# A change to a kernel

A Trainium2 kernel in raw Bass. Each change is traced through the code before it is run; then its result is given, and at the end why.

## The inputs

From the reference program:

~~~python
D_MODEL = 1024
BATCH = 1
SEQ = 256
DEPTH = 2
N_Q_HEADS = 8
N_KV_HEADS = 2
HEAD_DIM = 128
Q_GROUP = N_Q_HEADS // N_KV_HEADS
ATTN_WIDTH = N_Q_HEADS * HEAD_DIM
KV_WIDTH = N_KV_HEADS * HEAD_DIM
ROPE_AXIS_DIM = HEAD_DIM // 2
ROPE_THETA = 10000.0
GRID_W = 64
Q_BLOCK = 128
LRU_WIDTH = D_MODEL
LRU_BLOCKS = 8
LRU_BLOCK_W = LRU_WIDTH // LRU_BLOCKS
CONV_WIDTH = 4
CONV_PAD_LEFT = 2
CONV_PAD_RIGHT = 1
LRU_C = 8.0
N_BRANCHES = 2
IN_WIDTH = ATTN_WIDTH + 2 * KV_WIDTH + 2 * LRU_WIDTH + N_BRANCHES * D_MODEL
D_FF = 2816
N_EXPERTS = 8
TOP_K = 2
EXPERT_FF = 3584
N_DENSE = (DEPTH + 1) // 2
N_MOE = DEPTH // 2
N_MOD = 6
NORM_EPS = 1e-6
MEM_LEN = 256
MLA_HEADS = 6
MLA_NOPE = 64
MLA_ROPE = 32
MLA_V = 64
MLA_Q_RANK = 256
MLA_KV_RANK = 128
DIFF_HEADS = 6
DIFF_HD = 32
MOBA_HEADS = 4
MOBA_HD = 64
MOBA_BLOCK = 256
MOBA_TOPK = 3
MOBA_Q_CHUNK = 32
CROSS_HEADS = 4
CROSS_HD = D_MODEL // CROSS_HEADS
D_FF_2 = 4 * D_MODEL
EPS = 1e-6
NEG = -1e30
C_Q = MLA_Q_RANK
def setup_inputs(seed=0):
    out = dict(first_inputs(seed))
    for name, value in second_inputs(seed + 1).items():
        if name != "x":
            out[name + "_2"] = value
    return out
def setup_inputs(seed=0):
    import zlib
    import numpy as np
    out = dict(_drawn_inputs(seed))
    spreads = {}
    factors = {'q_norm_gain': 7.28,
     'k_norm_gain': 8.0,
     'lru_b_a': 8.0,
     'lru_b_x': 7.102,
     'router_b': 5.774,
     'attn_norm_2': 3.421,
     'mla_q_norm_2': 8.0,
     'mla_kv_norm_2': 8.0,
     'diff_lambda_q1_2': 3.888,
     'diff_lambda_k1_2': 8.0,
     'diff_sub_norm_2': 5.497,
     'cross_norm_2': 8.0,
     'mem_norm_2': 8.0,
     'final_norm_2': 2.878}
    for name, (base, spread) in spreads.items():
        noise = np.random.default_rng([zlib.crc32(name.encode()), seed]).standard_normal(out[name].shape)
        drawn = base * np.exp(spread * noise) if base else spread * noise
        out[name] = __import__('jax').numpy.asarray(drawn.astype(out[name].dtype))
    for name, factor in factors.items():
        out[name] = (out[name] * factor).astype(out[name].dtype)
    return out
~~~

## The kernel

This version passes the check below. Parts that the changes do not touch are left out, as marked.

~~~python
from contextlib import ExitStack
import math
import numpy as np
import concourse.bass as bass
from concourse import mybir
F32 = mybir.dt.float32
F32R = mybir.dt.float32r
I32 = mybir.dt.int32
ACT = mybir.ActivationFunctionType
ALU = mybir.AluOpType
X = mybir.AxisListType.X
P = 128
T = 256
TT = T // P
D = 1024
# ... lines 16 to 24 left out
FF, EXPERTS, EFF = 2816, 8, 3584
FT, EFT = FF // P, EFF // P
TOP_K = 2
HALF_LINE = 16
EXTRA = TOP_K * T // (P + 1)
TURNS = EXPERTS + EXTRA
# ... lines 31 to 104 left out
    (name, c), half = MIX_ITEMS[n // 2], n % 2
# ... lines 106 to 127 left out
    for p, (what, g, half) in enumerate(pieces):
# ... lines 129 to 140 left out
    cut = events.index(("piece", 3 * 2 * GROUPS - 5, "up", GROUPS - 1, 1)) + 1
# ... lines 142 to 162 left out
        self.value, self.who, self.nth, self.bank, self.rotation = {}, {}, {}, {}, []
# ... lines 164 to 301 left out
        for half in range(2):
# ... lines 303 to 337 left out
        self.value[key] = len(self.value) + 1
# ... lines 339 to 344 left out
class Stream:
    def __init__(self):
# ... lines 347 to 391 left out
        for l in range(L):
# ... lines 393 to 410 left out
            for g in range(FF2 // 512):
                self.add(("w1", l, g), ("mlp", l, 2 * g + 1))
                self.add(("w2", l, g), ("mlp_down", l, 2 * g + 1))
        self.first_half, self.slot, self.ready, self.before = [], [], [], []
# ... lines 415 to 417 left out
        for n, key in enumerate(self.items):
# ... lines 419 to 430 left out
            else:
                mlp = key[0] in ("w1", "w2")
# ... lines 433 to 448 left out
        for half in range(2):
# ... lines 450 to 457 left out
    grid_w, theta, half = 64, 10000.0, HD // 4
# ... lines 459 to 465 left out
    half = ROPE // 2
    f = np.float32
    return np.power(f(10000.0), -np.arange(half, dtype=f) / f(half)).astype(f).reshape(1, half)
def program(nc, I, out):
    plan, stream = Tiles(), Stream()
    with ExitStack() as ctx:
        sems = {}
        def sem(name):
            if name not in sems:
                sems[name] = ctx.enter_context(nc.semaphore(name))
            return sems[name]
        arena_cols = 32720
        arena = ctx.enter_context(nc.sbuf_tensor("arena", [P, arena_cols], F32))
        ring_offset = nc.sbuf_base
        arena_offset = ring_offset - 4 * arena_cols
        assert arena_cols % (4 * HALF_LINE) == HALF_LINE
        ring_mem = ctx.enter_context(nc.sbuf_tensor("ring", [P, RING_A, SLOT], F32))
# ... lines 483 to 488 stand in the diff
            def cut(self, *shape):
                n = int(np.prod(shape))
                v = arena[:, self.pos:self.pos + n]
                self.pos += n
                assert self.pos <= self.end, "the arena is full"
                if len(shape) == 1:
                    return v
                names = "abcd"[:len(shape)]
                return v.rearrange(f"p ({' '.join(names)}) -> p {' '.join(names)}",
                                   **dict(zip(names, shape)))
# ... lines 499 to 503 left out
        ident = everything.cut(P)
# ... lines 505 to 537 left out
        gx_at = one.pos
# ... lines 539 to 566 left out
        hT_hi, hT_lo = rounded("hT_hi", sg_at + 2048 + 3 * HALF_LINE, KD, T), rounded("hT_lo", TT * D, KD, T)
        merged_hi, merged_lo = rounded("merged_hi", sg_at + 2048 + 3 * HALF_LINE, KD, T), rounded("merged_lo", TT * D, KD, T)
        attn_hi, attn_lo = rounded("attn_hi", lru_at + SLOT + KD * T, KD, T), rounded("attn_lo", qT_at, KD, T)
        lru_hi = rounded("lru_hi", lru_at + SLOT, KD, T)
# ... lines 571 to 582 stand in the diff
        slot_index = expert.cut(P)
        y_at = expert.pos
        y_slots = expert.cut(D)
        weighted = Region(y_at, TT * P).cut(TT, P)
        y_hi_at = expert.pos
        expert.cut(512)
        route_at = expert.pos
# ... lines 590 to 592 left out
        y_hi, y_lo = rounded("y_hi", y_hi_at, 512), rounded("y_lo", y_at, 2, 512)
        last_y_hi = rounded("last_y_hi", route_at, 2, 512)
# ... lines 595 to 598 left out
                                            offset=ring_offset)
        late_rest = rounded("late_rest", late_at, 2, SLOT)
        xg_hi, xg_lo = rounded("xg_hi", TT * D, KD, P), rounded("xg_lo", TT * D + KD * P, KD, P)
# ... lines 602 to 608 stand in the diff
        place = Region(small_at + 22, 24).cut(TT, TURNS + 1)
        rsm_at = Region(small_at + 46, 114)
        lg, eq, cum, w1, w2, top = (rsm_at.cut(TT, EXPERTS) for _ in range(6))
        gap = rsm_at.cut(EXPERTS)
        more = rsm_at.cut(EXTRA).bitcast(I32)
        expert_of = rsm_at.cut(EXTRA).bitcast(I32)
# ... lines 615 to 620 stand in the diff
        mask = two.cut(TT, T)
        dist = two.cut(TT, T)
        rope2 = two.cut(2, TT, ROPE // 2)
# ... lines 624 to 670 left out
        posk_i, posq_i = setup2.cut(T).bitcast(I32), setup2.cut(TT).bitcast(I32)
# ... lines 672 to 704 left out
        value = plan.value
        ready = [sem(f"slot{h // 2}_{h % 2}_landed") for h in range(2 * RING_B)]
        pe_done = sem("pe_done")
# ... lines 708 to 796 left out
        def extra_turns(eng):
            eng.wait_ge(sem("extra_turns_known"), 1)
# ... lines 799 to 856 left out
        def piece(l, n):
            kind, j = steps_mlp[n]
            item = ("w1" if kind == "in" else "w2", l, j // 2)
# ... lines 860 to 877 left out
        def _(sp):
            for t in range(TT):
                sp.dma_start(x[:, t], I["x"][0, t * P:(t + 1) * P, :]).then_inc(sem(f"x_landed_{t}"), 16)
            def load(n):
                if stream.items[n][0] == "hold":
                    return
                if stream.before[n]:
                    sp.wait_ge(pe_done, max(value[stream.last_read[b]] for b in stream.before[n]))
                for dst, src in source(stream.items[n]):
                    sp.dma_start(dst, src).then_inc(ready[stream.first_half[n]], 16)
            for n in range(stream.before_experts):
                load(n)
            per_turn = 3 * GROUPS
            slot_per_turn = 16 * per_turn // RING_B
            def load_turn(turn, expert, first):
                for i in range(per_turn):
                    n = stream.before_experts + i
                    s = stream.slot[n]
# ... lines 896 to 901 stand in the diff
                        sp.wait_ge(sem("lru_dir_done"), 2 * L)
                        sp.wait_ge(sem("xn_ready"), 3 * 2 * L)
                    what, g = expert_slots()[i]
                    dst, src = expert_source(what, expert, g, slot_mem(s))
                    sp.dma_start(dst, src).then_inc(ready[2 * s], 16)
            def skip_turn(e):
                for n in range(stream.before_experts + per_turn - RING_B, stream.before_experts + per_turn):
                    s = stream.slot[n]
                    sp.wait_ge(ready[2 * s], (stream.ready[n] - slot_per_turn) + e * slot_per_turn)
                    sp.sem_inc(ready[2 * s], slot_per_turn)
            load_turn(0, 0, True)
            with sp.Fori(1, EXPERTS) as e:
                load_turn(e, e, False)
            extra = extra_turns(sp)
            with sp.Fori(EXPERTS, TURNS) as e:
                with sp.If(extra - e > -EXPERTS):
                    load_turn(e, expert_of_turn(sp, e), False)
                with sp.Else():
                    skip_turn(e)
            sp.wait_ge(pe_done, value["moe_up", TURNS - 1, GROUPS - 1])
            sp.dma_start(gain_row, I["final_gain"].rearrange("(o n) -> o n", o=1).partition_broadcast(P))\
                .then_inc(sem("final_gain_landed"), 16)
            for n in range(stream.before_experts + TURNS * per_turn, len(stream.items)):
                load(n)
            for t in range(TT):
                sp.wait_ge(sem("out_ready"), t + 1)
                sp.dma_start(out[0, t * P:(t + 1) * P, :], x[:, t]).then_inc(sem("out_stored"), 16)
            sp.wait_ge(sem("out_stored"), 16 * TT)
        @block.gpsimd
        def _(pool):
            chain = [0]
            def link(ins):
                chain[0] += 1
                ins.then_inc(sem("pool_chain"), 1)
                pool.wait_ge(sem("pool_chain"), chain[0])
            def load(dst, src, name):
                pool.dma_start(dst, src).then_inc(sem(name), 16)
            def wide(row):
                return row.rearrange("(o n) -> o n", o=1).partition_broadcast(P)
            link(pool.memset(ident, 0.0))
# ... lines 942 to 945 left out
            pool.affine_select(out=ident, in_=ident, compare_op=ALU.not_equal, fill=1.0, base=0,
                               pattern=[[-1, P]], channel_multiplier=1).then_inc(sem("constants"), 1)
            for i, name in enumerate(("rope_cos", "rope_sin")):
                load(rope1[:, i], I[name].rearrange("(t p) f -> p t f", p=P), "rope1_landed")
            for l in range(L):
                if l:
                    pool.wait_ge(sem("x_part_ready"), 4 * 2)
                load(gains1[:, 0], wide(I["q_norm_gain"][l]), "gains_landed")
# ... lines 954 to 959 stand in the diff
            pool.iota(slot_index.bitcast(I32), pattern=[[1, P]], base=0, channel_multiplier=0)\
                .then_inc(sem("route_constants"), 1)
            pool.memset(all_ones, 1.0).then_inc(sem("route_constants"), 1)
# ... lines 963 to 968 stand in the diff
            load(posk_i, I["positions_2"].partition_broadcast(P), "setup2_landed")
            for t in range(TT):
                load(posq_i[:, t:t + 1], I["positions_2"][:, t * P:(t + 1) * P].rearrange("o p -> p o"),
                     "setup2_landed")
            load(inv_freq, I["inv_freq"].partition_broadcast(P), "setup2_landed")
            for l in range(L):
                for i, name in enumerate(("diff_lambda_q1_2", "diff_lambda_k1_2",
                                          "diff_lambda_q2_2", "diff_lambda_k2_2")):
                    load(lams[:, l, i], wide(I[name][l]), "setup2_landed")
            link(pool.memset(mask, 0.0))
            for t in range(TT):
                pool.affine_select(out=mask[:, t], in_=mask[:, t], compare_op=ALU.is_ge, fill=NEG,
# ... lines 981 to 983 left out
            for t in range(TT):
                pool.affine_select(out=dist[:, t], in_=dist[:, t], compare_op=ALU.is_ge, fill=1e33,
# ... lines 986 to 988 left out
            load(gain_row2, wide(I["final_norm_2"]), "final_norm_landed")
        @block.tensor
        def _(pe):
            freed_seen = {}
            def open_bank(key):
                n = plan.bank[key]
                if n >= 4:
                    before = plan.rotation[n - 4]
                    who, nth = plan.who[before], plan.nth[before]
                    if freed_seen.get(who, 0) < nth:
                        pe.wait_ge(emptied[who], nth)
                        freed_seen[who] = nth
                return bank(key)
            def done(mm):
                mm.then_inc(pe_done, 1)
# ... lines 1004 to 1016 left out
            def keep_busy(b, n):
                for _ in range(n):
                    pe.matmul(b[:, 0:P], ident, ident, start=True, stop=True)
            def turn(name, l, src, sem_name, before):
                for t in range(TT):
                    for j in range(4):
                        if t == 0:
                            b = open_bank((name, l, j))
# ... lines 1025 to 1030 left out
                        for i in range(2):
                            k = 2 * j + i
                            mm = pe.transpose(b[:, i * T + t * P:i * T + (t + 1) * P],
                                              src[:, t, k * P:(k + 1) * P], ident)
# ... lines 1035 to 1042 left out
            def project_T(name, l, key, act, tiles, first=0, n=512, ready=None):
                w = wcols(key, n)
                for j in range(tiles):
                    b = open_bank((name, l, first + j))
# ... lines 1047 to 1297 left out
            pe.wait_ge(sem("rows_landed"), 16 * L * 14)
# ... lines 1299 to 1302 left out
            for l in range(L):
# ... lines 1304 to 1361 left out
                keep_busy(open_bank(("tr2", l, 0)), 8)
                turn("tr2", l, xn if l == 0 else xn_moe, "xn_ready", 3 * (2 * l + 1))
# ... lines 1364 to 1372 left out
                if l == 0:
                    for n, (kind, j) in enumerate(steps_ffn):
                        pe.wait_ge(sem("rest_ready"), 2 * n + 2)
                        parts = [(0, 0), (0, 1), (1, 0)]
                        if kind == "in":
                            b = open_bank(("ffn", j))
# ... lines 1379 to 1414 left out
            b = open_bank(("rt",))
            for t in range(TT):
                for k in range(KD):
                    mm = pe.matmul(b[:, t * EXPERTS:(t + 1) * EXPERTS], hT[:, k, t * P:(t + 1) * P], rw[:, k, :],
# ... lines 1419 to 1423 left out
            b = open_bank(("pos",))
            pe.matmul(b[:, 0:EXPERTS], before_me, chosen[:, 0], start=True, stop=True)
            pe.matmul(b[:, EXPERTS:2 * EXPERTS], before_me, chosen[:, 1], start=True, stop=False)
            pe.matmul(b[:, EXPERTS:2 * EXPERTS], all_ones, chosen[:, 0], start=False, stop=True)
            pe.matmul(b[:, 2 * EXPERTS:3 * EXPERTS], all_ones, chosen[:, 0], start=True, stop=False)
            done(pe.matmul(b[:, 2 * EXPERTS:3 * EXPERTS], all_ones, chosen[:, 1], start=False, stop=True))
            base_acc = acc_uses[0]
            def open_at(key_of, e):
                before = plan.rotation[plan.bank[key_of(1)] - 4]
                who = plan.who[before]
                pe.wait_ge(emptied[who], (plan.nth[before] - turn_empties[who]) + e * turn_empties[who])
                return bank(key_of(1))
            def scatter(b, t, c, y_part):
# ... lines 1437 to 1445 stand in the diff
                            mm = pe.matmul(b[:, i * P:(i + 1) * P], xn_moe[:, t, k * P:(k + 1) * P],
                                           to_slots[:, t], start=(t == 0), stop=(t == 1))
                    done(mm)
            def expert_part(events, e, back=0):
# ... lines 1450 to 1483 left out
                for kind, *at in events:
                    if kind == "piece":
# ... lines 1486 to 1488 left out
                        else:
                            if half == 0:
                                b = open_at(lambda i: ("moe_" + what, i, g), e)
                            project(b, p, g)
                    elif kind == "scatter":
# ... lines 1494 to 1497 left out
                        for t in range(TT):
                            scatter(open_at(lambda i: ("scatter", i, c, t), e), t, c, y_hi[:, :])
                    elif kind == "turn":
                        g = at[0]
                        pe.wait_ge(emptied["dve"], nth_at(lambda i: ("moe_up", i, g), e, back))
                        for m in range(4):
                            mm = pe.transpose(acc(1, 1)[:, m * P:(m + 1) * P], hidden_moe[:, m * P:(m + 1) * P], ident)
                        done(mm)
                    else:
                        pe.wait_ge(sem("weighted_ready"), 1 + e)
                        for t in range(TT):
# ... lines 1509 to 1516 stand in the diff
                pe.wait_ge(pe_done, (value["moe_up", 0, GROUPS - 1] - turn_steps) + e * turn_steps)
# ... lines 1518 to 1524 stand in the diff
            expert_part(moe_head, 0)
            over_turns(pe, expert_turn, skipped)
            keep_busy(open_bank(("last_scatter", 0)), 7)
            pe.wait_ge(pe_done, value["moe_up", TURNS - 1, GROUPS - 1])
            pe.sem_inc(pe_done, 2)
            expert_part(moe_tail, TURNS, 1)
            freed_seen["dve"] = plan.nth["moe_up", TURNS - 1, 0]
            freed_seen["act"] = plan.nth["moe_gate", TURNS - 1, 0]
            keep_busy(open_bank(("last_scatter", 0)), 8)
            pe.wait_ge(sem("to_tokens_hot_ready"), 1 + TURNS)
            for i in range(2 * TT):
                if i < 2:
                    pe.wait_ge(sem("y_split_ready"), 2 * TURNS + i + 1)
                scatter(open_bank(("last_scatter", i)), i // 2, i % 2, last_y_hi[:, i % 2])
            pe.wait_ge(acc_emptied, base_acc + 1 + TURNS)
            acc_uses[0] += TURNS + 1
            for l in range(L):
                if l == 0:
                    keep_busy(open_bank(("tr3", l, 0)), 20)
                turn("tr3", l, xn2, "xn2_ready", 3 * 3 * l)
# ... lines 1545 to 1553 left out
                b = open_bank(("mv", l))
# ... lines 1555 to 1560 left out
                turn("trm", l, mem_nat, "mem_normed", 0)
                pe.wait_ge(sem("latents_normed"), l + 1)
                for j in range(2):
                    b = open_bank(("trc", l, j))
                    for i in range(2 - j):
                        k = 2 * j + i
                        for t in range(TT):
                            mm = pe.transpose(b[:, i * T + t * P:i * T + (t + 1) * P],
                                              cqn[:, t, k * P:(k + 1) * P], ident)
# ... lines 1570 to 1574 left out
                for t in range(TT):
                    for c in range(2):
                        b = open_bank(("uq", l, t, c))
# ... lines 1578 to 1581 left out
                for t in range(TT):
                    for c in range(2):
                        b = open_bank(("ukv", l, t, c))
# ... lines 1585 to 1591 left out
                for j in range(6):
                    b = open_bank(("tra", l, j))
                    src = qh if j < 3 else ka
                    for i in range(2):
                        for t in range(TT):
                            mm = pe.transpose(b[0:QKD, i * T + t * P:i * T + (t + 1) * P],
                                              src[:, t, 2 * (j % 3) + i, :], ident)
# ... lines 1599 to 1693 left out
        def _(act):
            chain = [0]
            taken = [0]
            def link(ins):
                chain[0] += 1
                ins.then_inc(sem("act_chain"), 1)
                act.wait_ge(sem("act_chain"), chain[0])
# ... lines 1701 to 1807 left out
            def load(dst, src, name):
                act.dma_start(dst, src).then_inc(sem(name), 16)
# ... lines 1810 to 1845 left out
            for l in range(L):
# ... lines 1847 to 1943 left out
                def round_merged(j):
                    act.wait_ge(sem("merged_part"), 4 * l + j + 1)
                    f(merged_hi[:, 2 * j:2 * j + 2], hT[:, 2 * j:2 * j + 2], ACT.Copy)\
# ... lines 1947 to 1952 stand in the diff
                lru_gates(0)
                act.wait_ge(sem("xc_ready"), KD * (l + 1))
                if l == 0:
# ... lines 1956 to 2008 left out
                def round_weights(n):
                    items, halves = ffn_piece(n)
                    act.wait_ge(pe_done, ffn_value(n - 2) if n >= 2 else value["wo", 0, TT - 1] if n else value["yl", 0, 3])
# ... lines 2012 to 2056 left out
                act.wait_ge(sem("y_gated"), (c + 1) + e * 2)
# ... lines 2058 to 2105 left out
            def expert_turn(e):
                round_weights_of(0, e)
                evict_tokens(bank(("gather", 1, 0)), step_at(lambda i: ("gather", i, 0), e))
                act.wait_ge(emptied["act"], nth_at(lambda i: ("gather", i, 0), e))
                round_tokens(0)
                round_weights_of(1, e)
                act.wait_ge(emptied["dve"], nth_at(lambda i: ("gather", i, 1), e))
# ... lines 2113 to 2133 left out
            act.wait_ge(emptied["act"], plan.nth["first_gather", 0])
            round_tokens(0)
            act.wait_ge(emptied["dve"], plan.nth["first_gather", 1])
# ... lines 2137 to 2291 left out
        def _(dve):
            chain = [0]
            taken = [0]
            def link(ins):
                chain[0] += 1
                ins.then_inc(sem("dve_chain"), 1)
                dve.wait_ge(sem("dve_chain"), chain[0])
# ... lines 2299 to 2302 left out
            def tt(o, a, b, op):
                return dve.tensor_tensor(o, a, b, op)
            def ts(o, a, s1, op0, s2=None, op1=None):
                return dve.tensor_scalar(o, a, s1, s2, op0) if op1 is None else dve.tensor_scalar(o, a, s1, s2, op0, op1)
            def stt(o, a, s, b, op0, op1):
                return dve.scalar_tensor_tensor(out=o, in0=a, scalar=s, in1=b, op0=op0, op1=op1)
# ... lines 2309 to 2313 left out
            def norm_tile(t, src, dst, name):
                inverse_deviation(t)
                for a, z in ((0, D),) if t == 0 else ((0, 512), (512, D)):
                    ts(dst[:, t, a:z], src[:, t, a:z], rstd[:, t:t + 1], ALU.mult).then_inc(sem(name), 1)
# ... lines 2318 to 2448 left out
            def rest_2(l, n):
                at, raw, rest, hi = piece_2(l, n)
                dve.wait_ge(sem("rounded_2"), N_2 * l + n + 1)
                tt(rest, raw, hi.bitcast(F32), ALU.subtract).then_inc(sem("rest_ready_2"), 1)
# ... lines 2453 to 2463 left out
            def rest_of_heads(l, name, nth, a, z):
                dve.wait_ge(sem(name + "_rounded"), nth)
                tt(hT_lo[:, a:z], oT[:, a:z], oT_hi[:, a:z].bitcast(F32), ALU.subtract).then_inc(sem(name + "_split"), 1)
# ... lines 2467 to 2505 left out
            for l in range(L):
# ... lines 2507 to 2510 left out
                def rest_of_piece(n):
                    at, raw, rest, hi = mix_piece(l, n)
                    dve.wait_ge(sem("mix_rounded"), MIX_PIECES * l + n + 1)
                    tt(rest, raw, hi.bitcast(F32), ALU.subtract).then_inc(sem("mix_rest_ready"), 1)
                def rest_of_h(j):
                    dve.wait_ge(sem("hT_mix_rounded"), 4 * l + j + 1)
                    tt(hT_lo[:, 2 * j:2 * j + 2], hT[:, 2 * j:2 * j + 2], hT_hi[:, 2 * j:2 * j + 2].bitcast(F32),
                       ALU.subtract).then_inc(sem("hT_split_mix_ready"), 1)
# ... lines 2519 to 2535 left out
                if l == 0:
# ... lines 2537 to 2546 left out
                    ts(spc, q, -8.0, ALU.mult).then_inc(sem("softplus_ready"), 1)
                rest_of_piece(4)
                rest_of_piece(5)
                def lru(d):
                    dve.wait_ge(sem("decay_ready"), 2 * l + d + 1)
                    stt(rg, rg, 1.0, tg, ALU.add, ALU.mult).then_inc(sem("one_minus_a2"), 1)
# ... lines 2553 to 2612 left out
                            dve.wait_ge(sem("dve_chain"), chain[0] - KD + k + 1 if tap == 2 else chain[0] - KD + k + 1)
# ... lines 2614 to 2671 left out
                def rest_of_weights(n):
                    items, halves = ffn_piece(n)
                    for half in range(2):
                        dve.wait_ge(sem("rounded_ready"), 2 * n + half + 1)
                        tt(ffn_piece_part(n, 1, half, False), halves[half],
                           ffn_piece_part(n, 0, half, True), ALU.subtract).then_inc(sem("rest_ready"), 1)
                def rest_of_hidden(j):
                    dve.wait_ge(sem("ffn_hidden_rounded"), j + 1)
                    tt(hidden_split_ffn[:, 1, j % 4], hg[:, j % 4], hidden_split_ffn[:, 0, j % 4].bitcast(F32),
                       ALU.subtract).then_inc(sem("ffn_hidden_split_ready"), 1)
                if l == 0:
                    rest_of_weights(0)
                add_and_norm(BY_HALF, lambda t, c: value["wo", l, t] if c else value["wo_first", l, 1],
                             gb[:, 0], tmp1, xn if l == 0 else xn_moe, "xn_ready")
# ... lines 2686 to 2688 left out
                else:
                    for j in (1, 3):
                        b = full(dve, ("tr2", l, j))
                        for i in range(2):
                            k = 2 * j + i
                            ins = ts(hT[:, k], b[:, i * T:(i + 1) * T], scale[:, k:k + 1], ALU.mult,
                                     shift[:, k:k + 1], ALU.add)
                        empty(ins, ("tr2", l, j))
                        for n in (j - 1, j):
                            dve.wait_ge(sem("ffn_hT_rounded"), n + 1)
                            tt(hT_lo[:, 2 * n:2 * n + 2], hT[:, 2 * n:2 * n + 2],
                               hT_hi_ffn[:, 2 * n:2 * n + 2].bitcast(F32), ALU.subtract)\
# ... lines 2701 to 2720 left out
            for t in range(TT):
                ins = tt(lg[:, t], b[:, t * EXPERTS:(t + 1) * EXPERTS], rb, ALU.add)
            empty(ins, ("rt",))
            dve.wait_ge(emptied["dve"], taken[0])
            def first_of_largest(src, top8, dst):
# ... lines 2726 to 2728 left out
                for t in range(TT):
                    ins = ts(eq[:, t], src[:, t], top8[:, t, 0:1], ALU.is_equal)
                link(ins)
                for t in range(TT):
                    ins = dve.tensor_tensor_scan(cum[:, t], ones8, eq[:, t], 0.0, ALU.mult, ALU.add)
                link(ins)
                link(ts(cum, cum, 1.0, ALU.is_equal))
                link(tt(dst, eq, cum, ALU.mult))
            link(dve.memset(ones8, 1.0))
            first_of_largest(lg, top, w1)
            link(stt(l2, w1, -3e38, lg, ALU.mult, ALU.add))
            first_of_largest(l2, top2, w2)
            tt(chosen, w1, w2, ALU.add).then_inc(sem("chosen_ready"), 1)
            for t in range(TT):
                ins = tt(gap[:, t:t + 1], top2[:, t, 0:1], top[:, t, 0:1], ALU.subtract)
            link(ins)
            ts(gap[:, 2:4], gap[:, 0:2], -1.0, ALU.mult).then_inc(sem("top_gap"), 1)
            dve.wait_ge(sem("top_weights"), 1)
            for t in range(TT):
                link(ts(w2[:, t], w2[:, t], gap[:, 4 + t:5 + t], ALU.mult))
                link(stt(comb[:, t, 0:EXPERTS], w1[:, t], gap[:, 6 + t:7 + t], w2[:, t], ALU.mult, ALU.add))
            b = full(dve, ("pos",))
            pos = b[:, 0:2 * EXPERTS].rearrange("p (t e) -> p t e", t=TT)
            dve.memset(place, -1.0)
            dve.tensor_copy(n_tokens, b[:, 2 * EXPERTS:3 * EXPERTS])
            empty(stt(cum, pos, 1.0, chosen, ALU.add, ALU.mult), ("pos",))
            dve.wait_ge(emptied["dve"], taken[0])
# ... lines 2756 to 2778 stand in the diff
                dve.wait_ge(sem("to_tokens_ready"), 1 + e)
                ts(to_tokens_hot[:, :], to_tokens, 0.0, ALU.is_gt).then_inc(sem("to_tokens_hot_ready"), 1)
            def find_slots(e):
                for t in range(TT):
                    ins = ts(to_slots[:, t], slot_index, place[:, t, bass.ds(e, 1)], ALU.is_equal)
# ... lines 2784 to 2789 stand in the diff
                for c in range(2):
                    stt(y_slots[:, c * 512:(c + 1) * 512], acc(0, c), slot_weight,
                        gb[:, 1, c * 512:(c + 1) * 512], ALU.mult, ALU.mult).then_inc(sem("y_gated"), 1)
            def rest_of_y(c, rounded_part, e):
                dve.wait_ge(sem("y_rounded"), (c + 1) + e * 2)
                tt(y_lo[:, c], y_slots[:, c * 512:(c + 1) * 512], rounded_part.bitcast(F32), ALU.subtract)\
                    .then_inc(sem("y_split_ready"), 1)
            def rest_of_tokens(b, gathered, e):
                def rest(half):
                    dve.wait_ge(sem("xg_rounded"), (half + 1) + e * 2)
                    tt(xg_lo[:, 4 * half:4 * half + 4, :], xg[:, 4 * half:4 * half + 4],
                       xg_hi[:, 4 * half:4 * half + 4, :].bitcast(F32), ALU.subtract).then_inc(sem("xg_split_ready"), 1)
                dve.wait_ge(pe_done, gathered)
                for i in range(4):
                    k = 4 + i
                    ins = ts(xg[:, k], b[:, i * P:(i + 1) * P], scale[:, k:k + 1], ALU.mult,
# ... lines 2806 to 2809 left out
            def rest_of_weights_of(p, e):
                s = stream.slot[piece_slot(p)]
                dve.wait_ge(sem("moe_rounded"), (p + 1) + e * n_pieces)
                tt(piece_cols(rest_mem(s), p), piece_cols(slot_mem(s), p),
                   weights_hi[:, p % HI_BUFFERS].bitcast(F32), ALU.subtract).then_inc(sem("moe_rest_ready"), 1)
            def rest_of_hidden(nth, a, z, e, back=0):
                dve.wait_ge(sem("hidden_moe_rounded"), of_turn_at(nth, GROUPS + 1, e, back))
                tt(hidden_split_moe[:, 1, a:z], acc(1, 1)[:, a:z], hidden_split_moe[:, 0, a:z].bitcast(F32),
                   ALU.subtract).then_inc(sem("hidden_moe_ready"), 1)
# ... lines 2819 to 2821 left out
            def expert_head(e):
                for kind, *at in moe_head:
                    if kind == "piece":
                        p, what, g, half = at
                        if (what, half) == ("up", 1):
# ... lines 2827 to 2829 left out
                            if g == TURN_AT - 2:
                                dve.wait_ge(sem("to_slots_ready"), 1 + e)
                                for t in range(TT):
                                    ins = ts(weighted[:, t], to_slots[:, t], comb[:, t, bass.ds(e, 1)], ALU.mult)
# ... lines 2834 to 2846 left out
                    elif kind == "turn":
# ... lines 2848 to 2850 left out
            def expert_turn(e):
                rest_of_weights_of(0, e)
                rest_of_tokens(bank(("gather", 1, 1)), step_at(lambda i: ("gather", i, 1), e), e)
# ... lines 2854 to 2872 left out
            taken[0] += 1
            for p in range(2):
                rest_of_weights_of(p, 0)
# ... lines 2876 to 2881 stand in the diff
            expert_head(0)
            over_turns(dve, expert_turn, skipped)
            rest_of_hidden(GROUPS, 0, 256, TURNS, 1)
            rest_of_hidden(GROUPS + 1, 256, 512, TURNS, 1)
            for n in range(2):
                rest_2(0, n)
            taken[0] += TURNS * turn_empties["dve"] - 1
            gated_y(value["moe_down", TURNS - 1, GROUPS - 1])
            for c in range(2):
                rest_of_y(c, last_y_hi[:, c], TURNS)
            dve.sem_inc(acc_emptied, 1)
            for t in range(TT):
# ... lines 2894 to 2901 left out
                ts(st[:, 4 + t:5 + t], st[:, 8 + t:9 + t], EPS / D, ALU.mult, EPS * EPS, ALU.add)\
# ... lines 2903 to 2906 left out
            for t in range(TT):
                ins = ts(x[:, t], gained[:, t], st[:, 8 + t:9 + t], ALU.mult)
            link(ins)
            dve.sem_inc(sem("x_final"), 1)
            def second_block_tables():
# ... lines 2912 to 2914 left out
                for t in range(TT):
                    link(ts(dist[:, t], posk, posq[:, t:t + 1], ALU.subtract))
                    ins = stt(dist[:, t], dist[:, t], -1.0, dist[:, t], ALU.mult, ALU.max)
                ins.then_inc(sem("dist_ready"), 1)
                for t in range(TT):
                    ins = ts(ang[:, 0, t], inv_freq, posq[:, t:t + 1], ALU.mult)
# ... lines 2921 to 2924 left out
                c2 = float(np.float32(round((two_pi - c1) * 2 ** 21) / 2 ** 21))
                c3 = two_pi - c1 - c2
                link(ts(ang[:, 1], ang[:, 0], 1.0 / two_pi, ALU.mult, magic, ALU.add))
                link(ts(ang[:, 1], ang[:, 1], magic, ALU.subtract))
                for c in (c1, c2, c3):
                    link(stt(ang[:, 0], ang[:, 1], -c, ang[:, 0], ALU.mult, ALU.add))
                ts(ang[:, 2], ang[:, 0], 3.1415925, ALU.min, -3.1415925, ALU.max)
                ts(ang[:, 3], ang[:, 0], 0.5, ALU.mult).then_inc(sem("angles"), 1)
# ... lines 2933 to 2938 left out
            def second_block_tables_end():
                dve.wait_ge(sem("lambda_exp"), 1)
                init = [0.8 - 0.6 * math.exp(-0.3 * l) for l in range(L)]
                for l in range(L):
                    link(tt(lam[:, 4 + l:5 + l], lam[:, 2 * l + 1:2 * l + 2], lam[:, 2 * l:2 * l + 1], ALU.subtract))
                    link(ts(lam[:, 4 + l:5 + l], lam[:, 4 + l:5 + l], init[l], ALU.subtract))
                    ts(vt2[:, V2L(l) + SUBN:V2L(l) + SUBN + 1], vt2[:, V2L(l) + SUBN:V2L(l) + SUBN + 1],
# ... lines 2946 to 2949 left out
                link(ts(rope2[:, 0], rope2[:, 0], -2.0, ALU.mult, 1.0, ALU.add))
            for l in range(L):
# ... lines 2952 to 3040 left out
                def rest_of_weights(n):
                    item, halves, number = piece(l, n)
                    for half in range(2):
                        dve.wait_ge(sem("rounded_ready"), 2 * number + half + 1)
                        tt(piece_part(number, 1, half, False), halves[half],
                           piece_part(number, 0, half, True), ALU.subtract).then_inc(sem("rest_ready"), 1)
                def rest_of_hidden(j):
                    dve.wait_ge(sem("hidden_rounded"), n2 * l + j + 1)
                    tt(hidden_split[:, 1, j % 4], squared[:, j % 2], hidden_split[:, 0, j % 4].bitcast(F32),
                       ALU.subtract).then_inc(sem("hidden_split_ready"), 1)
# ... lines 3051 to 3101 left out
~~~

## The check

Each version is built for the chip and then run in the instruction-level simulator with its race detector on. The run must end, and the outputs must be finite and agree with the reference within bounds. A version can fail by a data race, a semaphore race, a deadlock, NaN or inf, wrong values, a read of memory that it has not written, or a refusal by the build. The simulator fills memory that was never written with NaN and refuses most reads of bytes that still belong to an earlier tile. The race detector takes semaphore waits and drains, with what follows from them, as order. Queue order serves between TensorE's matmuls and transposes, except in the row-tile case below; on another engine it does not order a compute instruction's write after an earlier compute instruction's read, whatever the distance. It also counts as data races, when nothing orders them, two engines on one PSUM bank and 32-partition quadrant, reads included; two matmuls from different row tiles of one tiling mode into one bank and quadrant; and two Pool instructions in which different Q7 cores both read or both write the same 16 partitions, the cores being counted from each operand's start partition. A wait on an engine's compute instruction covers its earlier compute instructions. Most reads of SBUF or PSUM bytes last written under another tensor's name are refused, padding included.

## Change 1, to the kernel above

~~~diff
--- before.py
+++ after.py
@@ -483,6 +483,7 @@
         def rounded(name, at, *shape):
             return nc.alloc_sbuf_tensor_at(name, [P, *shape], F32R, offset=arena_offset + 4 * at)
         ps = ctx.enter_context(nc.psum_tensor("ps", [P, 8, 512], F32))
+        slot_rows = nc.dram_tensor("slot_rows", (TURNS * P, D), F32).ap()
         class Region:
             def __init__(self, start, size):
                 self.pos, self.end = start, start + size
@@ -571,12 +572,14 @@
         lru_lo = rounded("lru_lo", gx_at, KD, T)
         mod_row = Region(TT * D, KD * T).cut(4, 512)
         tmp1 = Region(xc_at + D, D).cut(2, 512)
+        blank = Region(gx_at, D).cut(D)
         tmpT = Region(xc_at, 2048).cut(2, 512)
         hid = Region(qk_at, 3072)
         silu_b, hg = hid.cut(4, T), hid.cut(4, T)
         expert = Region(xc_at, arena_cols - xc_at)
         hidden_split_moe = rounded("hidden_split_moe", free_at + 2 * HALF_LINE, 2, 512)
         xn_moe = expert.cut(TT, D)
+        rows_moe = xn_moe[:, 0]
         to_slots = Region(rope1_at, TT * P).cut(TT, P)
         to_tokens_at = expert.pos
         to_tokens = expert.cut(T)
@@ -602,7 +605,7 @@
         xg = Region(TT * D + KD * P, KD * P).cut(KD, P)
         before_me, all_ones = (Region(y_at + i * P, P).cut(P) for i in range(2))
         gain_row = Region(TT * D, D).cut(D)
-        rpp = Region(route_at, 1024)
+        rpp = Region(y_at + 2 * TT * P, 512)
         rw = rpp.cut(KD, EXPERTS)
         rb = rpp.cut(EXPERTS)
         comb = Region(small_at, 22).cut(TT, TURNS)
@@ -615,6 +618,8 @@
         l2, top2, chosen = (rpp.cut(TT, EXPERTS) for _ in range(3))
         ones8, n_tokens, crowded, nth_crowded = (rpp.cut(EXPERTS) for _ in range(4))
         picked = rpp.cut(EXTRA, EXPERTS)
+        row_of = rpp.cut(2, TT, EXPERTS)
+        row_sum, row_index = rpp.cut(2 * TT), rsm_at.cut(2 * TT).bitcast(I32)
         of_turn = rpp.cut(2 * TT + 1, EXTRA, EXPERTS)
         of_turn_sum = rpp.cut(2 * TT + 1, EXTRA)
         two = Region(free_at, free_size)
@@ -896,6 +901,11 @@
                     if not first:
                         before = stream.last_read[stream.before[n + per_turn][-1]]
                         sp.wait_ge(pe_done, (value[before] - turn_steps) + turn * turn_steps)
+                        if i == 0:
+                            sp.wait_ge(sem("rows_scattered"), 16 * 2 * TT)
+                            rows_of_turn = slot_rows.rearrange("(e p) d -> e p d", p=P)[bass.ds(turn, 1)]
+                            sp.dma_start(rows_moe, rows_of_turn.rearrange("e p d -> p (e d)"))\
+                                .then_inc(sem("slot_rows_landed"), 16)
                     elif stream.before[n]:
                         sp.wait_ge(pe_done, max(value[stream.last_read[b]] for b in stream.before[n]))
                     else:
@@ -954,6 +964,11 @@
                 load(gains1[:, 1], wide(I["k_norm_gain"][l]), "gains_landed")
                 for i, v in enumerate((2, 5)):
                     load(gb[0:1, i], I["b_mod"][l:l + 1, v * D:(v + 1) * D], "gates_landed")
+                if l == 0:
+                    pool.wait_ge(pe_done, value["yl", 0, 3])
+                    link(pool.memset(blank, 0.0))
+                    for e in range(TURNS):
+                        load(slot_rows[e * P:(e + 1) * P, :], blank, "slot_rows_blank")
             pool.wait_ge(sem("merged"), L)
             load(rw, I["router_w"][0].rearrange("(k p) e -> p k e", p=P), "router_landed")
             load(rb, wide(I["router_b"][0]), "router_landed")
@@ -963,6 +978,11 @@
             pool.wait_ge(sem("route_constants"), 2)
             pool.affine_select(out=before_me, in_=all_ones, compare_op=ALU.is_gt, fill=0.0, base=0,
                                pattern=[[1, P]], channel_multiplier=-1).then_inc(sem("route_constants"), 1)
+            pool.wait_ge(sem("slot_rows_blank"), 16 * TURNS)
+            pool.wait_ge(sem("row_index_ready"), 1)
+            for n in range(2 * TT):
+                pool.indirect_dma_start(slot_rows, bass.IndirectOffsetOnAxis(row_index[:, n:n + 1], 0),
+                                        xn_moe[:, n % TT], None).then_inc(sem("rows_scattered"), 16)
             pool.wait_ge(pe_done, value["moe_down", TURNS - 1, GROUPS - 1])
             load(mem_nat, I["mem_2"][0].rearrange("(t p) d -> p t d", p=P), "mem_landed")
             pool.wait_ge(emptied["dve"], plan.nth["last_scatter", 2 * TT - 1])
@@ -1437,9 +1457,9 @@
                 hot = to_tokens_hot[:, t * P:(t + 1) * P]
                 pe.matmul(b, hot, y_part, start=True, stop=False)
                 done(pe.matmul(b, hot, y_lo[:, c], start=False, stop=True))
-            def gather(open_tile):
+            def first_gather():
                 for half in range(2):
-                    b = open_tile(half)
+                    b = open_bank(("first_gather", half))
                     for i in range(4):
                         k = 4 * half + i
                         for t in range(TT):
@@ -1509,8 +1529,13 @@
                             mm = pe.transpose(acc(1, 0)[:, t * P:(t + 1) * P], weighted[:, t], ident)
                         done(mm)
             def expert_turn(e):
-                pe.wait_ge(sem("to_slots_ready"), 1 + e)
-                gather(lambda half: open_at(lambda i: ("gather", i, half), e))
+                pe.wait_ge(sem("slot_rows_landed"), 16 * e)
+                for half in range(2):
+                    b = open_at(lambda i: ("gather", i, half), e)
+                    for i in range(4):
+                        k = 4 * half + i
+                        mm = pe.transpose(b[:, i * P:(i + 1) * P], rows_moe[:, k * P:(k + 1) * P], ident)
+                    done(mm)
                 expert_part(moe_tail, e, 1)
                 expert_part(moe_head, e)
             def skipped(e):
@@ -1518,7 +1543,7 @@
                 pe.sem_inc(pe_done, turn_steps)
             keep_busy(acc(0, 0), 13)
             pe.wait_ge(sem("to_slots_ready"), 1)
-            gather(lambda half: open_bank(("first_gather", half)))
+            first_gather()
             keep_busy(acc(1, 0), 7)
             for j in range(4):
                 wait_emptied(pe, plan.rotation[plan.bank["first_gather", 0] + 1 - j])
@@ -1947,6 +1972,8 @@
                         .then_inc(sem("merged_rounded"), 1)
                 g0, sg0, ya0, yl0 = (MIX_AT[name, 0] for name in ("gx", "sg", "ya", "yl"))
                 round_piece(g0 + 3)
+                if l:
+                    act.wait_ge(sem("slot_rows_blank"), 16 * TURNS)
                 gelu(0)
                 gelu(1)
                 modulation(l, 5)
@@ -2756,23 +2783,6 @@
             link(ts(place[:, :, 0:EXPERTS], cum, 1.0, ALU.subtract))
             dve.wait_ge(sem("route_constants"), 3)
             link(dve.tensor_copy(slot_index, slot_index.bitcast(I32)))
-            link(ts(crowded, n_tokens, float(P), ALU.is_gt))
-            link(dve.tensor_tensor_scan(nth_crowded, ones8, crowded, 0.0, ALU.mult, ALU.add))
-            for i in range(EXTRA):
-                ins = stt(picked[:, i], nth_crowded, float(i + 1), crowded, ALU.is_equal, ALU.mult)
-            link(ins)
-            one_row = lambda v: v.unsqueeze(1).to_broadcast([P, EXTRA, EXPERTS])
-            for t in range(TT):
-                tt(of_turn[:, t], picked, one_row(cum[:, t]), ALU.mult)
-                tt(of_turn[:, TT + t], picked, one_row(comb[:, t, 0:EXPERTS]), ALU.mult)
-            link(tt(of_turn[:, 2 * TT], picked, one_row(slot_index[:, 0:EXPERTS]), ALU.mult))
-            link(dve.tensor_reduce(of_turn_sum, of_turn, X, ALU.add))
-            ts(more[0:1, 0:1], nth_crowded[0:1, EXPERTS - 1:EXPERTS], 1.0, ALU.mult)
-            ts(expert_of[0:1], of_turn_sum[0:1, 2 * TT], 1.0, ALU.mult).then_inc(sem("extra_turns_known"), 1)
-            for t in range(TT):
-                dve.tensor_copy(comb[:, t, EXPERTS:TURNS], of_turn_sum[:, TT + t])
-                ins = ts(place[:, t, EXPERTS:TURNS], of_turn_sum[:, t], float(P + 1), ALU.subtract)
-            link(ins)
             dve.memset(slot_weight, 0.0)
             dve.memset(to_tokens, 0.0).then_inc(sem("to_tokens_ready"), 1)
             def tokens_hot(e):
@@ -2784,6 +2794,38 @@
                 ins.then_inc(sem("to_slots_ready"), 1)
             find_slots(0)
             tokens_hot(0)
+            def rest_of_routing():
+                link(ts(crowded, n_tokens, float(P), ALU.is_gt))
+                link(dve.tensor_tensor_scan(nth_crowded, ones8, crowded, 0.0, ALU.mult, ALU.add))
+                for i in range(EXTRA):
+                    ins = stt(picked[:, i], nth_crowded, float(i + 1), crowded, ALU.is_equal, ALU.mult)
+                link(ins)
+                one_row = lambda v: v.unsqueeze(1).to_broadcast([P, EXTRA, EXPERTS])
+                for t in range(TT):
+                    tt(of_turn[:, t], picked, one_row(cum[:, t]), ALU.mult)
+                    tt(of_turn[:, TT + t], picked, one_row(comb[:, t, 0:EXPERTS]), ALU.mult)
+                link(tt(of_turn[:, 2 * TT], picked, one_row(slot_index[:, 0:EXPERTS]), ALU.mult))
+                link(dve.tensor_reduce(of_turn_sum, of_turn, X, ALU.add))
+                ts(more[0:1, 0:1], nth_crowded[0:1, EXPERTS - 1:EXPERTS], 1.0, ALU.mult)
+                ts(expert_of[0:1], of_turn_sum[0:1, 2 * TT], 1.0, ALU.mult).then_inc(sem("extra_turns_known"), 1)
+                for t in range(TT):
+                    dve.tensor_copy(comb[:, t, EXPERTS:TURNS], of_turn_sum[:, TT + t])
+                    ins = ts(place[:, t, EXPERTS:TURNS], of_turn_sum[:, t], float(P + 1), ALU.subtract)
+                link(ins)
+                here, after = row_of[:, 0], row_of[:, 1]
+                link(ts(crowded, nth_crowded, float(P), ALU.mult, float(P * (EXPERTS - 2)), ALU.add))
+                link(stt(crowded, slot_index[:, 0:EXPERTS], -float(P), crowded, ALU.mult, ALU.add))
+                link(ts(here, place[:, :, 0:EXPERTS], float(P), ALU.is_ge))
+                link(tt(here, here, crowded.unsqueeze(1).to_broadcast([P, TT, EXPERTS]), ALU.mult))
+                link(tt(here, here, place[:, :, 0:EXPERTS], ALU.add))
+                link(stt(here, slot_index[:, 0:EXPERTS].unsqueeze(1).to_broadcast([P, TT, EXPERTS]), float(P), here,
+                         ALU.mult, ALU.add))
+                link(tt(l2, chosen, w1, ALU.subtract))
+                link(tt(after, here, l2, ALU.mult))
+                link(tt(here, here, w1, ALU.mult))
+                link(dve.tensor_reduce(row_sum, row_of.rearrange("p c t e -> p (c t) e"), X, ALU.add))
+                ts(row_index, row_sum, 1.0, ALU.mult).then_inc(sem("row_index_ready"), 1)
+                dve.wait_ge(sem("row_index_ready"), 1)
             scale, shift = modc[:, 1, 3 * KD:4 * KD], modc[:, 1, 2 * KD:3 * KD]
             def gated_y(before):
                 dve.wait_ge(pe_done, before)
@@ -2876,6 +2918,7 @@
             rest_of_tokens(bank(("first_gather", 1)), value["first_gather", 1], 0)
             for p in range(2, 4):
                 rest_of_weights_of(p, 0)
+            rest_of_routing()
             gated_y(step_at(lambda i: ("moe_down", i, GROUPS - 1), 0, 1))
             rest_of_weights_of(4, 0)
             first_half_of_y(0)
~~~

### Trace

1. Hunks, in diff order.
 - 483: new DRAM tensor `slot_rows`, 1408 x 1024 F32 (TURNS = 8 + 512//129 = 11).
 - 571: `blank` on `gx_at`, 1024 columns; `rows_moe` is `xn_moe[:, 0]`.
 - 602: `rpp` moves from `route_at` to `y_at + 512` and shrinks to 512 columns.
 - 615: `row_of`, `row_sum` from `rpp`; `row_index` from `rsm_at`.
 - 896: SP loads 128 rows per turn into `rows_moe`; semaphores `rows_scattered`, `slot_rows_landed`.
 - 954 and 963: Pool blanks `slot_rows` and scatters four times; `slot_rows_blank`, `row_index_ready`.
 - 1437, 1509, 1518: PE uses the one-hot gather for turn 0 only; later turns transpose `rows_moe`.
 - 1947: ACT waits for the blanking in layer 1.
 - 2756, 2784, 2876: the routing tail moves into `rest_of_routing()`, called later and extended.

2. Do the cuts fit? `rpp`: rw 64, rb 8, l2/top2/chosen 48, four of 8 = 32, picked 24, row_of 32, row_sum 4, of_turn 120, of_turn_sum 15: 347 of 512. `rsm_at`: 96 + 8 + 3 + 3 = 110, plus 4 for `row_index` = 114, exactly the region. `assert self.pos <= self.end` holds.

3. Does the moved `rpp` land on something live? From the cuts, `y_at` = xc_at + 2048 + 256 + 128 = xc_at + 2432, so `rpp` is xc_at + 2944..3456, and the old one was xc_at + 3968..4992. `all_ones` and `before_me` end at xc_at + 2688, `weighted` likewise. No overlap with these. `slot_index` and `all_ones` below it and the old `rpp` above it are all written behind `pool.wait_ge(sem("merged"), L)`. The 2048-column merged buffers cannot fit in the 1280-column gap between them. Smaller buffers there are left out, so this rests on the printed neighbours.

4. `rpp` now lies in the second half of `y_slots`, and `y_lo` covers the same bytes. Who overwrites it first? `gated_y` for turn 0 writes `y_slots`, just after `rest_of_routing()`. Both run on DVE, where the check takes no write-after-read from queue order. The last lines are `ts(row_index, row_sum, ...).then_inc(sem("row_index_ready"), 1)` and `dve.wait_ge(sem("row_index_ready"), 1)`; that wait covers all earlier DVE instructions. PE reads of `rw` and `chosen` ended before the `rt` and `pos` results were taken. Later turns read `comb`, `place`, `expert_of` and `more`, all outside `rpp`. The name also holds: arena writes, arena reads, `y_lo` only afterwards.

5. Arithmetic of the row numbers. `place` is position for a chosen expert, -1 otherwise. `crowded` becomes 128*(nth + 6 - e). For expert 3 at position 20: here = 0 + 20 + 384 = 404, turn 3 slot 20. For the first crowded expert at position 130: 128*(1+6-e) + 130 + 128e = 1026, turn 8 slot 2, agreeing with the extra turn's `P + 1` subtraction from `cum`. Largest: nth 3, turn 10, rows below 1408. `w1` is still the first choice (only `w2` was scaled), and chosen - w1 is the second. The products leave one nonzero term per row. `row_sum` is ordered (c t), so n = 0..3 has t = n % 2, matching `xn_moe[:, n % TT]`.

6. Dependencies inside `rest_of_routing`: each consumed result is linked; `comb` copies precede a linked `ts`. `crowded` is overwritten after linked readers. `find_slots(0)` moved earlier needs only columns 0 of `place`, linked before. Columns 8..10 are written before any extra turn on DVE; other engines reach `more` and `expert_of` through `extra_turns_known`, still incremented once.

7. Blanking. Pool waits `pe_done` for ("yl", 0, 3), after PE's reads of `lru_lo` on those bytes, then `link(pool.memset(blank, 0.0))`, then 11 DMAs of 16, total 176. Could a later write hit `blank` while DMAs read it? Layer 1's `gelu(0)` is behind `act.wait_ge(sem("slot_rows_blank"), 16 * TURNS)`. The feed-forward buffers between the two are left out, and `round_weights(0)` starts at the same PE value; no printed line places them on `gx_at`. It stays an unseen point. Pool's hold-up does not block PE: layer 1's loads already waited for `x_part_ready`.

8. Scatter. Pool waits 176 and `row_index_ready`; the latter covers the DVE writes of `xn_moe` and `row_index`. Operands are SBUF and DRAM on Pool's software DMA. The DMA skill page asks for unique indices within one DMA: each token has its own slot, and the two choices go to different experts. Across the four DMAs the rows are disjoint too, so their lack of order harms nothing by address. Whether the detector sees actual rows is not shown. The shared semaphore is waited only at 64, the full total.

9. SP, turn 1: it waits PE's last read of the slot's earlier item, then 64, then loads rows 128..255 and adds 16. Does PE need turn 1's rows before reaching that value? Piece 0's slot last held item 21 - RING_B of turn 0. RING_B is not printed; since `slot_per_turn` divides 336, candidates such as 7 or 3 give item 14 or 18, pieces up to 37, and the head runs through piece 3*2*7 - 5 = 37. So the value precedes turn 1's gather and no cycle arises. The first gather precedes it as well, so overwriting `xn_moe[:, 0]` is ordered, and 64 orders it after the scatter reads.

10. Middle turn 5: SP's wait lies in turn 4's head, after turn 4's transposes of `rows_moe`; it adds the fifth 16, and PE waits 80. Only one row load is in flight at a time. In skipped turns neither side uses the semaphore; skips come last since the test is monotone in e.

11. PE: four F32 transposes per half of a 128 x 128 block into 512 columns, one bank; `done` once per half, as before, so `turn_steps` stands. Output is dims by slots, same layout as the one-hot product; unused slots read zero from the blanking. The removed `to_slots_ready` wait: turns after 0 no longer read `to_slots` on PE, and DVE itself waits `1 + e` before `weighted`. `find_slots(1)` follows `dve.wait_ge(pe_done, gathered)` of the first gather, in `rest_of_tokens`.

12. `rows_of_turn.rearrange("e p d -> p (e d)")` merges a size-one axis, giving [128, 1024] to match `rows_moe`. Only the builder's treatment of that axis is open.

13. No fault follows from the printed lines. The riskiest access is SP's overwrite of `xn_moe[:, 0]`, closed by `sp.wait_ge(sem("rows_scattered"), 16 * 2 * TT)` with the `pe_done` wait above it. Remaining doubts are `blank` against unseen layer 0 buffers and the four unordered scatters, both possible data races. A pass is forecast.

Verdict before the run: it passes the check (chance of passing: 69 in 100).

### Result

The version passed the check. It also gave the right result on a Trainium2 chip.

## Why change 1 passed

A near version failed with a data race:

~~~text
RaceCondition: Single-core race (core 0)
WRITE(arena) without proper synchronization with prior op READ(arena) which is DVE instruction #629, but this WRITE is only synchronized with DVE instructions through #628.
Prior Instruction I-18478 : DVE TensorScalarPtr wait:S[dve_chain]>=160 out=[dt.int32@arena_set+18580:[[32720, 128], [1, 4]]] in=[dt.float32@arena_set+18576:[[32720, 128], [1, 4]], 1] op0=AluOpType.mult reverse0=False op1=AluOpType.bypass reverse1=False apply_transpose=False is_tensor_scalar_addr=False is_scalar_tensor_tensor=False is_tensor_tensor_scan=False negate_second_output=False  update:S[row_index_ready]++1
[cut]
~~~

From that version to this one:

~~~diff
--- before.py
+++ after.py
@@ -620,5 +620,5 @@
         picked = rpp.cut(EXTRA, EXPERTS)
         row_of = rpp.cut(2, TT, EXPERTS)
-        row_sum, row_index = rpp.cut(2 * TT), rpp.cut(2 * TT).bitcast(I32)
+        row_sum, row_index = rpp.cut(2 * TT), rsm_at.cut(2 * TT).bitcast(I32)
         of_turn = rpp.cut(2 * TT + 1, EXTRA, EXPERTS)
         of_turn_sum = rpp.cut(2 * TT + 1, EXTRA)
@@ -906,5 +906,5 @@
                             rows_of_turn = slot_rows.rearrange("(e p) d -> e p d", p=P)[bass.ds(turn, 1)]
                             sp.dma_start(rows_moe, rows_of_turn.rearrange("e p d -> p (e d)"))\
-                                .then_inc(sem("rows_landed"), 16)
+                                .then_inc(sem("slot_rows_landed"), 16)
                     elif stream.before[n]:
                         sp.wait_ge(pe_done, max(value[stream.last_read[b]] for b in stream.before[n]))
@@ -1530,5 +1530,5 @@
                         done(mm)
             def expert_turn(e):
-                pe.wait_ge(sem("rows_landed"), 16 * e)
+                pe.wait_ge(sem("slot_rows_landed"), 16 * e)
                 for half in range(2):
                     b = open_at(lambda i: ("gather", i, half), e)
@@ -2826,4 +2826,5 @@
                 link(dve.tensor_reduce(row_sum, row_of.rearrange("p c t e -> p (c t) e"), X, ALU.add))
                 ts(row_index, row_sum, 1.0, ALU.mult).then_inc(sem("row_index_ready"), 1)
+                dve.wait_ge(sem("row_index_ready"), 1)
             scale, shift = modc[:, 1, 3 * KD:4 * KD], modc[:, 1, 2 * KD:3 * KD]
             def gated_y(before):
~~~

The easiest place to break is the new home of `rpp`. It starts at `y_at + 2 * TT * P`, that is `y_at` + 512, so it is the second half of `y_slots`. `rest_of_routing()` is followed at once by `gated_y`, whose c = 1 pass writes those columns on the same engine. The check's rule decides: outside TensorE, queue order does not order a compute instruction's write after an earlier compute instruction's read.

The last reader is `ts(row_index, row_sum, 1.0, ALU.mult)`. It reads `row_sum`, 208 columns into `rpp` (`y_at` + 720). `dve.wait_ge(sem("row_index_ready"), 1)` makes DVE wait for that read before `gated_y`.

The near version lacked that wait. Its message names this instruction (in 18576, out 18580, increment of `row_index_ready`) as the prior READ, DVE #629, with the WRITE ordered only through #628: the `link` on the reduce. The writer is cut from the message; `gated_y`'s c = 1 `stt` is likely.

There `row_index` also lay in `rpp`, next to `row_sum`, where `gated_y` could overwrite it while Pool's `indirect_dma_start` still used it. The DVE wait on `row_index_ready` does not cover those DMAs; cutting it from `rsm_at` takes it out of `y_slots`. That half alone: not run. The third difference is the semaphore: the near version counted SP's row loads on `rows_landed`, which PE has already waited for at `16 * L * 14`, so `pe.wait_ge(sem("rows_landed"), 16 * e)` held back nothing. The message does not report that fault.

The trace in hindsight. Step 4 decided it: it names the `y_slots` overlap, the queue-order rule and the closing wait. It does not say why `row_index` had to leave `rpp`, and step 13 ranks SP's overwrite of `xn_moe[:, 0]` as riskiest, although the near run failed on `row_sum`.

One false step: step 5, "The products leave one nonzero term per row". It is at most one; expert 0, position 0 gives row 0, hence none. The sum is still right. The other counts recompute: 347, 114, 1026, 176, 336, 80.

Step 9 guessed `RING_B`; steps 3, 7 and 11 lean on left-out lines. For the simulator, the pass settles the doubts on `blank`, the four scatters and the size-one `rearrange`. The chip run shows right values only.

To carry over. When scratch is moved onto a buffer that the same Vector queue writes next, check that a wait or an explicit drain covers the last read of the scratch, and that anything a DMA still reads lies outside that buffer or that the queue first waits for that DMA.
